# A change to a kernel

A Trainium2 kernel in Tile for eight cores. Each change is traced through the code before it is run; then its result is given, and at the end why.

## The inputs

From the reference program:

~~~python
D_MODEL = 1024
BATCH = 1
SEQ = 2048
DEPTH = 1
GRID_W = 64
CTX_LEN = 256
HEAD_DIM = 64
ATT_W = D_MODEL // 2
NA_HEADS = ATT_W // HEAD_DIM
NA_ROWS_MAX = 8
NA_COLS = 16
NA_QCOLS = 16
SG_W = D_MODEL // 4
SG_GROUPS = 4
SG_CHUNK = 128
CV_W = D_MODEL // 4
CV_GROUPS = 4
CV_KERNEL = 31
MIX_W = ATT_W + SG_W + CV_W
N_IN = 3 * ATT_W + 2 * SG_W + 2 * CV_W
D_FF = 256 * ((8 * D_MODEL // 3 + 255) // 256)
FFN_KERNEL = 3
EPS = 1e-6
NEG_INF = -1e30
kernel_name = "hybrid_natten_gmlp_conformer_dit"
_drawn_inputs = setup_float32
def setup_float32(seed: int = 0) -> dict:
    key = jax.random.key(0)
    ks = jax.random.split(key, 24)
    D = D_MODEL
    def n(k, shape, s):
        return jax.random.normal(k, shape, jnp.float32) * s
    return {
        "x": n(ks[0], (BATCH, SEQ, D), 1.0),
        "c": n(ks[1], (BATCH, D), 1.0),
        "ctx": n(ks[2], (BATCH, CTX_LEN, D), 1.0),
        "c_ctx": n(ks[3], (D,), 1.0),
        "ada_w": n(ks[4], (DEPTH, D, 6 * D), 0.5 * D ** -0.5),
        "ada_b": n(ks[5], (DEPTH, 6 * D), 0.02),
        "norm1_g": 1.0 + n(ks[6], (DEPTH, D), 0.05),
        "w_in": n(ks[7], (DEPTH, D, N_IN), D ** -0.5),
        "na_rpb": n(ks[8], (DEPTH, NA_HEADS, 2 * NA_ROWS_MAX - 1, 2 * NA_COLS - 1), 0.5),
        "sg_norm_g": 1.0 + n(ks[9], (DEPTH, SG_W), 0.05),
        "sg_norm_b": n(ks[10], (DEPTH, SG_W), 0.02),
        "sg_w": n(ks[11], (DEPTH, SG_GROUPS, SG_CHUNK, SG_CHUNK), SG_CHUNK ** -0.5),
        "sg_b": 1.0 + n(ks[12], (DEPTH, SG_GROUPS, SG_CHUNK), 0.1),
        "cv_w": n(ks[13], (DEPTH, CV_KERNEL, CV_W), CV_KERNEL ** -0.5),
        "cv_b": n(ks[14], (DEPTH, CV_W), 0.02),
        "cv_norm_g": 1.0 + n(ks[15], (DEPTH, CV_W), 0.05),
        "cv_norm_b": n(ks[16], (DEPTH, CV_W), 0.02),
        "w_out": n(ks[17], (DEPTH, MIX_W, D), MIX_W ** -0.5),
        "norm2_g": 1.0 + n(ks[18], (DEPTH, D), 0.05),
        "ffn_w_up": n(ks[19], (DEPTH, D, 2 * D_FF), D ** -0.5),
        "ffn_conv_w": n(ks[20], (DEPTH, FFN_KERNEL, D_FF), FFN_KERNEL ** -0.5),
        "ffn_conv_b": n(ks[21], (DEPTH, D_FF), 0.02),
        "ffn_w_down": n(ks[22], (DEPTH, D_FF, D), D_FF ** -0.5),
        "final_norm_g": 1.0 + n(ks[23], (D,), 0.05),
    }
def setup_float32(seed=0):
    import zlib
    import numpy as np
    out = dict(_drawn_inputs(seed))
    spreads = {}
    factors = {'ctx': 3.263,
     'norm1_g': 4.757,
     'na_rpb': 7.868,
     'sg_norm_g': 8.0,
     'sg_norm_b': 22.964,
     'sg_b': 5.053,
     'cv_b': 48.034,
     'cv_norm_g': 51.378,
     'cv_norm_b': 174.631,
     'norm2_g': 3.609,
     'ffn_conv_b': 26.999}
    for name, (base, spread) in spreads.items():
        noise = np.random.default_rng([zlib.crc32(name.encode()), seed]).standard_normal(out[name].shape)
        drawn = base * np.exp(spread * noise) if base else spread * noise
        out[name] = __import__('jax').numpy.asarray(drawn.astype(out[name].dtype))
    for name, factor in factors.items():
        out[name] = (out[name] * factor).astype(out[name].dtype)
    return out
def setup_inputs():
    return {k: jnp.asarray(v).astype(jnp.bfloat16) for k, v in setup_float32(0).items()}
~~~

## The kernel

This version passes the check below. Parts that the changes do not touch are left out, as marked.

~~~python
import contextlib
import numpy as np
import ml_dtypes
import concourse.bass as bass
import concourse.tile as tile
from concourse import mybir
from concourse.libnrt import (
    PhysicalAddress,
    get_dma_mask_from_physical,
    logical_to_physical_core_id,
)
F32 = mybir.dt.float32
BF = mybir.dt.bfloat16
ACT = mybir.ActivationFunctionType
ALU = mybir.AluOpType
AX = mybir.AxisListType
ALL = ("core_a", "core_b", "hbm")
NC8 = [list(range(8))]
HS = 664
def input_shard_spec():
    return {
        "ctx": (None, ALL, None),
    }
# ... lines 24 to 36 left out
def _edge_table():
    e = np.ones((8, 128, 2), np.float32)
    e[0, :, 0] = 0.0
    e[7, :, 1] = 0.0
    return e
def _peer(arm, r):
    base = arm.logical - arm.logical % 8
    ph = logical_to_physical_core_id(base + r, arm.node_id_4, trn_type="TRN2")
    return PhysicalAddress.from_phys(ph, node_id=arm.node_id_4), get_dma_mask_from_physical(
        arm.pa.phys, ph
    )
def _pick(mask, n):
    es = [e for e in range(16) if mask >> e & 1][:n]
    assert len(es) == n, (hex(mask), n)
    return sum(1 << e for e in es)
def _two_masks(m1, m2):
    if bin(m1).count("1") <= bin(m2).count("1"):
        a = _pick(m1, 8)
        b = _pick(m2 & ~a, 8)
    else:
        b = _pick(m2, 8)
        a = _pick(m1 & ~b, 8)
    return a, b
def kernel(tc, ins, outs):
    nc = tc.nc
# ... lines 62 to 64 left out
    ENG = mybir.EngineType
# ... lines 66 to 68 left out
    tab_d = nc.dram_tensor("rpb_tab", [32 * (8 * HS + 1)], BF)
    vd = nc.dram_tensor("v_rows", [768, 520], BF)
    outbuf = nc.dram_tensor("outbuf", [8, 256, 1024], BF)
    es = contextlib.ExitStack()
    with es:
        es.enter_context(tc.manual_schedule(engines={ENG.Pool, ENG.SP}))
        cp = es.enter_context(tc.sbuf_pool(name="const", bufs=1))
        AR = es.enter_context(tc.sbuf_pool(name="arena", bufs=1))
        tp = es.enter_context(tc.sbuf_pool(name="tmp", bufs=2))
        class Region:
            def __init__(self, base, size):
                self.cur, self.end = base, base + size
            def tile(self, shape, dt=BF, name="t"):
                n = int(np.prod(shape[1:])) * mybir.dt.size(dt)
                n = (n + 31) // 32 * 32
                off = self.cur
                self.cur += n
                assert self.cur <= self.end, (name, self.cur, self.end)
                return AR.tile(shape, dt, name=name, offset=off)
        def tmp(n=256, dt=F32):
            return tp.tile([128, 288], F32, tag="f", name="ftmp", bufs=6)[:, 0:n]
        K = 1024
        w_in = Region(0, 40 * K).tile([128, 8, 2560], BF, name="w_in")
        w_out = Region(40 * K, 16 * K).tile([128, 8, 1024], BF, name="w_out")
        diag = Region(64 * K, 16 * K).tile([128, 62, 128], BF, name="diag")
        ada2 = Region(80 * K, 8 * K).tile([128, 8, 512], BF, name="ada2")
        EA = Region(88 * K, 20 * K)
        A = Region(109 * K, 40 * K)
        mod_a1 = cp.tile([128, 8, 4], F32, name="mod_a1")
        mod_a2 = cp.tile([128, 8, 4], F32, name="mod_a2")
        kvc = cp.tile([128, 8, 8, 32], BF, name="kvc")
        kall = cp.tile([128, 3, 4, 256], BF, name="kall")
        eprev = cp.tile([128, 8], BF, name="eprev")
        enext = cp.tile([128, 8], BF, name="enext")
# ... lines 103 to 114 left out
        rowsc = cp.tile([16, 128], BF, name="rowsc")
        rows0 = cp.tile([64, 128], BF, name="rows0")
        ident = cp.tile([128, 128], BF, name="ident")
        act.dma_start(out=rowsc[0:8], in_=ins["c"][0].rearrange("(a b) -> a b", b=128))
        act.dma_start(out=rowsc[8:16], in_=ins["c_ctx"][:].rearrange("(a b) -> a b", b=128))
        act.dma_start(out=ident[:], in_=ident_d[:, :])
        xs = EA.tile([128, 2, 1024], BF, name="xs")
        xh = EA.tile([64, 1024], BF, name="xh")
        ada1 = EA.tile([128, 8, 256], BF, name="ada1")
        ada_src = ins["ada_w"][0].rearrange("(k p) c -> p k c", p=128)
        def load_x(j):
            sp.dma_start(out=xs[:, j, :], in_=x2d[bass.ds(spid * 256 + 128 * j, 128), :])
        def load_ada1(k):
            sp.dma_start(out=ada1[:, k : k + 4], in_=ada_src[:, k : k + 4, bass.ds(spid * 256, 256)])
# ... lines 129 to 138 left out
        rows2 = cp.tile([62, 128], BF, name="rows2")
        sp.dma_start(out=rows2[:], in_=ins["cv_w"][0].rearrange("k (a b) -> (k a) b", b=128))
        tb = A.tile([8, HS], BF, name="tb")
# ... lines 142 to 146 left out
        def load_win(lo):
            for k in range(8):
                sp.dma_start(out=w_in[:, k, lo : lo + 512], in_=win_src[:, k, lo : lo + 512])
# ... lines 150 to 156 left out
        mask = A.tile([128, 2, 480], BF, name="mask")
# ... lines 158 to 161 left out
        biash = [A.tile([128, 8, 736], BF, name=f"bias{i}") for i in range(2)]
        def load_bias(half):
            for rq in range(4):
                off = 32 + (3 - rq) * 40 + (7 if half else 15)
                sp.dma_start(
                    out=biash[half][
                        rq * 32 : rq * 32 + 32, :, half * 256 : half * 256 + 480
                    ],
                    in_=bass.AP(tab_d, off, [[8 * HS, 32], [HS, 8], [1, 480]]),
                )
# ... lines 172 to 174 left out
        rows1 = cp.tile([102, 128], BF, name="rows1")
# ... lines 176 to 183 left out
        sgw = A.tile([128, 4, 128], BF, name="sgw")
        sp.dma_start(out=sgw[:], in_=ins["sg_w"][0].rearrange("g p q -> p g q"))
        sng = A.tile([128, 256], BF, name="sng")
        snb = A.tile([128, 256], BF, name="snb")
        sp.dma_start(out=sng[:], in_=ins["sg_norm_g"][0:1, :].partition_broadcast(128))
        sp.dma_start(out=snb[:], in_=ins["sg_norm_b"][0:1, :].partition_broadcast(128))
        edge = cp.tile([128, 2], F32, name="edge")
        sp.dma_start(out=edge[:], in_=edge_d[bass.ds(spid, 1), :, :].rearrange("o p c -> (o p) c"))
        eps = cp.tile([128, 1], F32, name="eps")
        dve.memset(eps[:], 1e-6)
        junk = cp.tile([128, 1], F32, name="junk")
        act.activation(junk[:], eps[:], ACT.Tanh)
        ones = cp.tile([128, 128], BF, name="ones")
        dve.memset(ones[:], 1.0)
        bd = cp.tile([128, 128], BF, name="bd")
        dve.memset(bd[:], 0.0)
        dve.memset(bd[0:64, 0:64], 1.0 / 64)
        dve.memset(bd[64:128, 64:128], 1.0 / 64)
        nhalf = cp.tile([128, 1], F32, name="nhalf")
        dve.memset(nhalf[:], -0.5)
        onesf = cp.tile([128, 128], F32, name="onesf")
        dve.memset(onesf[:], 1.0)
        bd2 = cp.tile([128, 2], BF, name="bd2")
        dve.memset(bd2[:], 0.0)
        dve.memset(bd2[0:64, 0:1], 1.0 / 64)
        dve.memset(bd2[64:128, 1:2], 1.0 / 64)
        ss = cp.tile([128, 3], F32, name="ss")
        dve.memset(ss[:], 1.0)
        p1 = es.enter_context(contextlib.ExitStack())
        ps = p1.enter_context(tc.psum_pool(name="ps1", bufs=8))
        def mm_tile(shape, dt=F32, name="mm"):
            return ps.tile(shape, dt, tag="a", name=name, bufs=8)
        colsc = cp.tile([128, 16], F32, name="colsc")
        p0 = mm_tile([128, 16], BF)
        pe.transpose(p0[:], rowsc[:], ident[0:16, 0:16])
        dve.tensor_copy(out=colsc[:], in_=p0[:])
        th = cp.tile([128, 16], F32, name="th")
        act.activation(th[:], colsc[:], ACT.Tanh, scale=0.5)
        dve.scalar_tensor_tensor(
            out=th[:], in0=th[:], scalar=1.0, in1=colsc[:], op0=ALU.add, op1=ALU.mult
        )
        cs = cp.tile([128, 8, 2], BF, name="cs")
        dve.tensor_scalar(
            out=cs[:].rearrange("p k s -> p s k"),
            in0=th[:].rearrange("p (s k) -> p s k", s=2),
            scalar1=0.5, scalar2=None, op0=ALU.mult,
        )
        pm = mm_tile([128, 4])
        for i in range(2):
            for k in range(8):
# ... lines 234 to 237 left out
        mm1 = cp.tile([128, 4], F32, name="mm1")
        dve.tensor_copy(out=mm1[:], in_=pm[:])
        identf = cp.tile([128, 128], F32, name="identf")
        dve.tensor_copy(out=identf[:], in_=ident[:])
        xsq = EA.tile([128, 1024], BF, name="xsq")
        xsq2 = EA.tile([128, 1024], BF, name="xsq2")
        act.activation(xsq[:], xs[:, 0, :], ACT.Square, accum_out=ss[:, 0:1])
        dve.tensor_tensor_reduce(
            out=xsq2[:], in0=xs[:, 1, :], in1=xs[:, 1, :], scale=1.0, scalar=0.0, op0=ALU.mult,
            op1=ALU.add, accum_out=ss[:, 1:2],
        )
        act.activation(xsq[0:64, :], xh[:], ACT.Square, accum_out=ss[0:64, 2:3])
        dve.tensor_scalar(
            out=ss[:], in0=ss[:], scalar1=1.0 / 1024, scalar2=1e-6, op0=ALU.mult, op1=ALU.add
        )
        rs1 = cp.tile([128, 3], F32, name="rs1")
        qz = cp.tile([128, 8, 256], BF, name="qz")
# ... lines 255 to 262 left out
        xT = cp.tile([128, 8, 320], BF, name="xT")
# ... lines 264 to 286 left out
        RSb = EA.tile([128, 320], BF, name="RSb")
        act.copy(RSb[:], prs[:])
        xnT = EA.tile([128, 8, 320], BF, name="xnT")
# ... lines 290 to 294 left out
        cols0 = cp.tile([128, 64], F32, name="cols0")
# ... lines 296 to 298 left out
        cols2 = cp.tile([128, 62], F32, name="cols2")
# ... lines 300 to 302 left out
        mod1 = cp.tile([128, 16, 2], F32, name="mod1")
# ... lines 304 to 307 left out
        A1 = cp.tile([128, 8, 2], F32, name="A1")
# ... lines 309 to 313 left out
        hT = A.tile([128, 8, 320], BF, name="hT")
        for k in range(8):
# ... lines 316 to 319 left out
            if k % 4 == 3:
                act.activation(
                    hT[:, k, 0:288], xnT[:, k, 0:288], ACT.Identity, bias=mod1[:, k, 0:1],
                    scale=A1[:, k, 0:1],
                )
            else:
                dve.tensor_scalar(
                    out=hT[:, k, 0:288], in0=xnT[:, k, 0:288], scalar1=A1[:, k, 0:1],
                    scalar2=mod1[:, k, 0:1], op0=ALU.mult, op1=ALU.add,
                )
        def winmm(p, col, lo, hi):
            for k in range(8):
                pe.matmul(
                    p, lhsT=w_in[:, k, col : col + 128], rhs=hT[:, k, lo:hi],
                    start=(k == 0), stop=(k == 7),
                )
        kvc_m = A.tile([128, 8, 32], BF, name="kvc_m")
        pc = mm_tile([128, 8, 32])
        for t in range(8):
            winmm(pc[:, t, :], 512 + t * 128, 288, 320)
# ... lines 340 to 344 left out
        vown = cp.tile([128, 2, 520], BF, name="vown")
        dve.memset(vown[:], 1.0)
        for t in range(4):
            p = mm_tile([128, 256])
            winmm(p[:], 512 + t * 128, 0, 256)
            if t % 2 == 0:
                dve.tensor_copy(out=kall[:, 1, t, :], in_=p[:])
            else:
                act.copy(kall[:, 1, t, :], p[:])
        for j in range(2):
            p = mm_tile([128, 512])
            for k in range(8):
                pe.matmul(
# ... lines 358 to 360 left out
            o_ = vown[:, j, :].rearrange("p (h e) -> p h e", e=65)
            i_ = p[:].rearrange("p (h e) -> p h e", e=64)
            dve.tensor_copy(out=o_[:, 0:4, 0:64], in_=i_[:, 0:4])
            act.copy(o_[:, 4:8, 0:64], i_[:, 4:8])
        for i in range(62):
            dve.tensor_scalar(
                out=diag[:, i, :], in0=ident[:], scalar1=cols2[:, i : i + 1], scalar2=None,
                op0=ALU.mult,
            )
        def neighbours(sem, to_prev, to_next):
            for arm in tc.SwitchCoreId([ENG.Pool], n=256):
                r = arm.logical % 8
                pp, m1 = _peer(arm, (r + 7) % 8)
                pn, m2 = _peer(arm, (r + 1) % 8)
                a, b = _two_masks(m1, m2)
                trs = []
                for m, pa_, lst in ((a, pp, to_prev), (b, pn, to_next)):
                    for src, dst in lst:
                        sub = _pick(m, 8 // len(lst))
                        m &= ~sub
                        trs.append(
                            bass.RemoteDMATransfer(
                                dma_engine_mask=sub, srcs=[src],
                                dsts=[bass.Dst(dst, rid=pa_.rid, pnc=pa_.pnc, write_sem=sem.sem)],
                            )
                        )
                cc.remote_dma_fused(trs)
        def vdv(i):
            return vd[256 * i : 256 * i + 256, :].rearrange("(j p) f -> p j f", p=128)
        EB = Region(88 * K, 21 * K)
        PTs = [EB.tile([128, 6, 128], BF, name=f"PT{i}") for i in range(3)]
        Pb = [EB.tile([128, 744], BF, name=f"P{i}") for i in range(3)]
        vL = [EB.tile([128, 4, 520], BF, name=f"vL{i}") for i in range(2)]
        for pb in Pb:
            pool.memset(pb[:, 736:744], 0.0)
        sp.dma_start(out=vdv(1), in_=vown[:])
# ... lines 397 to 403 left out
        def load_v(half):
            for g in range(4):
                sp.dma_start(
                    out=vL[half][0:120, g, :],
                    in_=bass.AP(
                        vd, (192 * g + 24 * half) * 520, [[64 * 520, 3], [520, 40], [1, 520]]
                    ),
                )
# ... lines 412 to 418 left out
        sgb = A.tile([128, 2, 128], BF, name="sgb")
# ... lines 420 to 430 left out
        def load_up(i):
            w = Region(up_off[i] * K, 8 * K).tile([128, 2, 8, 256], BF, name=f"w_up{i}")
            for s in (1, 0):
                for k in range(0, 8, 2):
                    sp.dma_start(
                        out=w[:, s, k : k + 2],
                        in_=up_src[:, k : k + 2, s * 2816 + i * 256 : s * 2816 + i * 256 + 256],
                    )
            w_up[i] = w
# ... lines 440 to 454 left out
        vc = cp.tile([128, 2, 520], BF, name="vc")
        dve.memset(vc[:], 1.0)
        kc_v = kvc[:].rearrange("p t r c -> p t (r c)")
        uT = A.tile([128, 2, 256], BF, name="uT")
        for t in range(2):
            p = mm_tile([128, 256])
            winmm(p[:], 1536 + t * 128, 0, 256)
            act.activation(uT[:, t, :], p[:], ACT.Gelu_apprx_tanh)
        vn = A.tile([128, 2, 256], BF, name="vn")
        for j in range(2):
            p = mm_tile([128, 256])
            for k in range(8):
                pe.matmul(
# ... lines 468 to 472 left out
            st = tp.tile([128, 6], F32, name="st", bufs=2)
            dve.bn_stats(st[:], gv)
            ag = tp.tile([128, 2], F32, name="ag", bufs=2)
            dve.bn_aggr(ag[:], st[:])
            dve.tensor_scalar(
                out=ag[:, 1:2], in0=ag[:, 1:2], scalar1=1e-6, scalar2=None, op0=ALU.add
            )
            rv = tp.tile([128, 1], F32, name="rv", bufs=2)
            pool.tensor_tensor(out=rv[:], in0=ag[:, 1:2], in1=nhalf[:], op=ALU.pow)
            gb = tp.tile([128, 256], BF, name="gb", bufs=2)
            dve.tensor_scalar(
                out=gb[:], in0=gv, scalar1=ag[:, 0:1], scalar2=rv[:], op0=ALU.subtract,
                op1=ALU.mult,
            )
            dve.tensor_tensor(out=gb[:], in0=gb[:], in1=sng[:], op=ALU.mult)
            dve.tensor_tensor(out=vn[:, j, :], in0=gb[:], in1=snb[:], op=ALU.add)
        for half in range(2):
            pv_ = mm_tile([128, 4, 128], BF)
            for t in range(4):
                pe.transpose(pv_[:, t, :], kc_v[:, 4 + t, half * 128 : half * 128 + 128], ident[:])
            dve.tensor_copy(
                out=vc[:, half, :].rearrange("p (h e) -> p h e", e=65)[:, :, 0:64],
                in_=pv_[:].rearrange("p t (s e) -> p (t s) e", e=64),
            )
        cols1 = cp.tile([128, 102], F32, name="cols1")
        p1_ = mm_tile([128, 102], BF)
        pe.transpose(p1_[:], rows1[:], ident[0:102, 0:102])
        dve.tensor_copy(out=cols1[:], in_=p1_[:])
        wsT = A.tile([128, 4, 128], BF, name="wsT")
        p3 = mm_tile([128, 4, 128], BF)
        for g in range(4):
            pe.transpose(p3[:, g, :], sgw[:, g, :], ident[:])
        dve.tensor_copy(out=wsT[:], in_=p3[:])
        hc = A.tile([128, 2, 288], BF, name="hc")
        fs = {}
        def f_gate(t):
            pg = mm_tile([128, 288])
            winmm(pg[:], 2304 + t * 128, 0, 288)
            sg_ = tmp(288)
            act.activation(sg_, pg[:], ACT.Tanh, scale=0.5)
            fs["sg"] = sg_
        def f_a(t):
            pa = mm_tile([128, 288])
            winmm(pa[:], 2048 + t * 128, 0, 288)
            sg_ = fs["sg"]
            for lo, hi, o in ((0, 256, 16), (256, 272, 0), (272, 288, 272)):
                dve.scalar_tensor_tensor(
                    out=hc[:, t, o : o + hi - lo], in0=sg_[:, lo:hi], scalar=1.0, in1=pa[:, lo:hi],
                    op0=ALU.add, op1=ALU.mult,
                )
            dve.tensor_scalar(
                out=hc[:, t, 0:16], in0=hc[:, t, 0:16], scalar1=edge[:, 0:1], scalar2=None,
                op0=ALU.mult,
            )
            dve.tensor_scalar(
                out=hc[:, t, 272:288], in0=hc[:, t, 272:288], scalar1=edge[:, 1:2], scalar2=None,
                op0=ALU.mult,
            )
        def f_mod2():
            pm2 = mm_tile([128, 4])
            for i in range(4):
                for k in range(8):
# ... lines 535 to 538 left out
            mm2 = cp.tile([128, 4], F32, name="mm2")
# ... lines 540 to 549 left out
        p2x = es.enter_context(contextlib.ExitStack())
        ps2 = p2x.enter_context(tc.psum_pool(name="ps2", bufs=1, reuse_waits="tile"))
        mixT = cp.tile([128, 8, 256], BF, name="mixT")
        def fill_tile(shape, dt=F32, name="fl"):
            return ps2.tile(shape, dt, tag="a", name=name, bufs=2)
        st_ = {}
        def unit_a(n):
            half, h = n // 8, n % 8
            c0 = 24 * half
            lo, cx, s0_ = (512, 256, 256) if half else (32, 512, 32)
            t = h // 2
            S = ps2.tile([128, 1024], F32, tag="S", name="S", bufs=2)
            lhs = qz[:, h, half * 128 : half * 128 + 128]
            for i in range(3):
                pe.matmul(
                    S[:, lo + 160 * i : lo + 160 * i + 160], lhsT=lhs,
                    rhs=kall[:, i, t, :].rearrange("p (r c) -> p r c", c=64)[:, :, c0 : c0 + 40],
                    start=True, stop=True,
                )
            pe.matmul(S[:, cx : cx + 256], lhsT=lhs, rhs=kc_v[:, t, :], start=True, stop=True)
            mn = tp.tile([128, 1], F32, name="mn", bufs=4)
            dve.tensor_tensor_reduce(
                out=S[:, s0_ : s0_ + 736], in0=S[:, s0_ : s0_ + 736],
                in1=biash[half][:, h, :], scale=1.0,
                scalar=3e38, op0=ALU.add, op1=ALU.min, accum_out=mn[:],
            )
            P = Pb[n % 3]
            act.activation(P[:, 0:736], S[:, s0_ : s0_ + 736], ACT.Exp, bias=mn[:], scale=-1.0)
            st_[n] = P
        def unit_b(n):
            P = st_.pop(n)
            half = n // 8
            l0, x0 = (256, 0) if half else (0, 480)
            pT = ps2.tile([128, 6, 128], BF, tag="pT", name="pT", bufs=1)
            for i in range(6):
                o = l0 + 120 * i if i < 4 else x0 + 128 * (i - 4)
                pe.transpose(pT[:, i, :], P[:, o : o + 128], ident[:])
            PT = PTs[n % 3]
            if n % 4 == 2:
                act.copy(PT[:], pT[:])
            else:
                dve.tensor_copy(out=PT[:], in_=pT[:])
            st_[n] = PT
        def unit_c(n):
            half, h = n // 8, n % 8
            if h % 4 == 0:
                st_["oq"] = ps2.tile([128, 4, 65], F32, tag="oq", name="oq", bufs=1)
            oq = st_["oq"]
            PT = st_.pop(n)
            for i in range(6):
                kk = 120 if i < 4 else 128
                vt = vL[half][0:120, i] if i < 4 else vc[:, i - 4]
                pe.matmul(
                    oq[:, h % 4, :], lhsT=PT[0:kk, i, :], rhs=vt[:, h * 65 : h * 65 + 65],
                    start=(i == 0), stop=(i == 5),
                )
            if h % 4 == 3:
                att = tp.tile([128, 4, 64], BF, name="att", bufs=2)
                rc = tp.tile([128, 4], F32, name="rc", bufs=2)
                dve.reciprocal(rc[:], oq[:, :, 64])
                dve.tensor_tensor(
                    out=att[:], in0=oq[:, :, 0:64],
                    in1=rc[:].unsqueeze(2).broadcast_to([128, 4, 64]), op=ALU.mult,
                )
                st_["att"] = att
        def unit_d(n):
            half, h = n // 8, n % 8
            att = st_.pop("att")
            pA = fill_tile([128, 2, 128], BF, name="pA")
            for i in range(2):
                pe.transpose(
                    pA[:, i, :], att[:, 2 * i : 2 * i + 2, :].rearrange("p h e -> p (h e)"), ident[:]
                )
            t0_ = h // 4 * 2
            act.copy(
                mixT[:, t0_ : t0_ + 2, :].rearrange("p t (r c) -> p t r c", c=64)[
                    :, :, :, half * 32 : half * 32 + 32
                ],
                pA[:].rearrange("p t (r c) -> p t r c", c=32),
            )
        yc = EB.tile([128, 2, 256], F32, name="yc")
        ycb = EB.tile([128, 2, 256], BF, name="ycb")
        def f_conv(t, part):
            if part == 0:
                fs["cv"] = fill_tile([128, 256])
            p = fs["cv"]
            for i in range(part * 4, min(31, part * 4 + 4)):
                pe.matmul(
                    p[:], lhsT=diag[:, 2 * i + t, :], rhs=hc[:, t, 1 + i : 257 + i],
                    start=(i == 0), stop=(i == 30),
                )
            if part < 7:
                return None
            def ev():
                act.activation(yc[:, t, :], p[:], ACT.Identity, bias=cols1[:, t : t + 1])
                dve.tensor_scalar(
                    out=ycb[:, t, :], in0=p[:], scalar1=cols1[:, t : t + 1], scalar2=None, op0=ALU.add
                )
            return ev
        def f_sgu(t):
            p = fill_tile([128, 2, 128])
            for j in range(2):
                for g in range(2):
                    pe.matmul(
                        p[g * 64 : g * 64 + 64, j, :],
                        lhsT=vn[:, j, (2 * t + g) * 64 : (2 * t + g) * 64 + 64],
                        rhs=wsT[:, 2 * t + g, :], start=True, stop=True,
                    )
            def ev():
                mx = tmp()
                dve.tensor_tensor(
                    out=mx.rearrange("p (a b) -> p a b", a=2), in0=p[:],
                    in1=sgb[:, t, :].unsqueeze(1).broadcast_to([128, 2, 128]), op=ALU.add,
                )
                pool.tensor_tensor(out=mixT[:, 4 + t, :], in0=mx, in1=uT[:, t, :], op=ALU.mult)
            return ev
        rsx = Region(109 * K, K).tile([128, 2, 4, 64], BF, name="rsx")
        tt = A.tile([128, 2, 256], BF, name="tt")
        vr = cp.tile([128, 2, 4], F32, name="vr")
        def f_gln1(t):
            p = fill_tile([128, 256])
            pe.matmul(p[:], lhsT=bd[:], rhs=ycb[:, t, :], start=True, stop=True)
            def ev():
                dve.tensor_tensor(out=yc[:, t, :], in0=yc[:, t, :], in1=p[:], op=ALU.subtract)
                def ev2():
                    act.activation(ycb[:, t, :], yc[:, t, :], ACT.Square)
                return ev2
            return ev
        def f_gln2(t):
            p = fill_tile([128, 2, 2])
            for j in range(2):
                pe.matmul(
                    p[:, j, :], lhsT=ycb[:, t, j * 128 : j * 128 + 128], rhs=bd2[:], start=True,
                    stop=True,
                )
            def ev():
                dve.tensor_scalar(
                    out=vr[:, t, :], in0=p[:].rearrange("p a b -> p (a b)"), scalar1=1e-6,
                    scalar2=None, op0=ALU.add,
                )
                pool.tensor_tensor(
                    out=vr[:, t, :], in0=vr[:, t, :], in1=nhalf[:].broadcast_to([128, 4]), op=ALU.pow
                )
                pool.tensor_copy(
                    out=rsx[:, t], in_=vr[:, t, :].unsqueeze(2).broadcast_to([128, 4, 64])
                )
            return ev
        def f_gln3(t):
            p = fill_tile([128, 2, 128])
            rv_ = rsx[:, t].rearrange("p (a g) e -> p a (g e)", g=2)
            for a in range(2):
                pe.matmul(p[:, a, :], lhsT=rv_[:, a, :], rhs=ident[:], start=True, stop=True)
            def ev():
                dve.tensor_tensor(
                    out=yc[:, t, :], in0=yc[:, t, :], in1=p[:].rearrange("p a c -> p (a c)"),
                    op=ALU.mult,
                )
                pool.tensor_scalar(
                    out=yc[:, t, :], in0=yc[:, t, :], scalar1=cvh[:, t : 1 + t],
                    scalar2=cvh[:, 2 + t : 3 + t], op0=ALU.mult, op1=ALU.add,
                )
                return ev2
            def ev2():
                return ev3
            def ev3():
                act.activation(tt[:, t, :], yc[:, t, :], ACT.Tanh)
                return ev4
            def ev4():
                dve.scalar_tensor_tensor(
                    out=mixT[:, 6 + t, :], in0=tt[:, t, :], scalar=1.0, in1=yc[:, t, :], op0=ALU.add,
                    op1=ALU.mult,
                )
            return ev
        Breg = Region(88 * K, 61 * K)
        mod2 = cp.tile([128, 32], F32, name="mod2")
        A2 = cp.tile([128, 8], F32, name="A2")
        x1T = Region(149 * K, 8 * K).tile([128, 8, 256], F32, name="x1T")
        sq2 = Region(157 * K, 4 * K).tile([128, 8, 256], BF, name="sq2")
        cvh = cp.tile([128, 4], F32, name="cvh")
        dve.tensor_scalar(out=cvh[:], in0=cols1[:, 2:6], scalar1=0.5, scalar2=None, op0=ALU.mult)
        def f_mod2b():
            dve.tensor_tensor(
                out=mod2[:], in0=mod_a2[:].rearrange("p r c -> p (r c)"), in1=cols0[:, 16:48],
                op=ALU.add,
            )
            dve.scalar_tensor_tensor(
                out=A2[:], in0=mod2[:, 16:24], scalar=1.0, in1=cols0[:, 56:64], op0=ALU.add,
                op1=ALU.mult,
            )
        def hv(ap, half):
            return ap.rearrange("p (r a c) -> p a r c", a=2, c=32)[:, half]
        def hc_(ap):
            return ap.rearrange("p (r c) -> p r c", c=32)
        def wout(half, t, alloc):
            p = alloc([128, 128], name="W")
            for n, k in enumerate((4, 5, 6, 7, 0, 1, 2, 3)):
                pe.matmul(
                    p[:], lhsT=w_out[:, k, t * 128 : t * 128 + 128], rhs=hv(mixT[:, k, :], half),
                    start=(n == 0), stop=(n == 7),
                )
            def ev():
                dve.scalar_tensor_tensor(
                    out=hv(x1T[:, t, :], half), in0=hc_(p[:]), scalar=mod2[:, t : t + 1],
                    in1=hv(xT[:, t, 0:256], half), op0=ALU.mult, op1=ALU.add,
                )
                return ev2
            def ev2():
                act.activation(
                    hc_(sq2[:, t, half * 128 : half * 128 + 128]), hv(x1T[:, t, :], half), ACT.Square
                )
            return ev
        h2 = Region(161 * K, 5 * K).tile([128, 8, 258], BF, name="h2")
        def norm2_a(half, alloc):
            p = alloc([128, 1], name="N2")
            for t in range(8):
                pe.matmul(
                    p[:], lhsT=sq2[:, t, half * 128 : half * 128 + 128], rhs=ones[:, 0:1],
                    start=(t == 0), stop=(t == 7),
                )
            v2 = tp.tile([128, 1], F32, name="v2", bufs=2)
            dve.tensor_scalar(
                out=v2[:], in0=p[:], scalar1=1.0 / 1024, scalar2=1e-6, op0=ALU.mult, op1=ALU.add
            )
            pool.tensor_tensor(out=v2[:], in0=v2[:], in1=nhalf[:], op=ALU.pow)
            fs["v2"] = v2
        def norm2_b(half, alloc):
            dg = tmp(128)
            dve.tensor_scalar(out=dg, in0=identf[:], scalar1=fs["v2"][:], scalar2=None, op0=ALU.mult)
            rs2 = alloc([128, 128], name="R2")
            pe.matmul(rs2[:], lhsT=onesf[:], rhs=dg, start=True, stop=True)
            return lambda t: norm2_t(half, rs2, t)
        def norm2_t(half, rs2, t):
            ht = tmp(128)
            dve.scalar_tensor_tensor(
                out=hc_(ht), in0=hv(x1T[:, t, :], half), scalar=A2[:, t : t + 1], in1=hc_(rs2[:]),
                op0=ALU.mult, op1=ALU.mult,
            )
            act.activation(
                hv(h2[:, t, 1:257], half), hc_(ht), ACT.Identity, bias=mod2[:, 8 + t : 9 + t]
            )
        for h in range(8):
            pool.tensor_tensor(
                out=biash[1][:, h, 256:736], in0=biash[1][:, h, 256:736], in1=mask[:, 1], op=ALU.add
            )
        fill = [lambda c=c: f_conv(0, c) for c in range(8)]
        fill += [
            lambda: f_conv(1, 0), lambda: f_conv(1, 1), lambda: f_gln1(0), lambda: f_conv(1, 2),
            lambda: f_conv(1, 3), lambda: f_conv(1, 4), lambda: f_gln2(0), lambda: f_conv(1, 5),
            lambda: f_conv(1, 6), lambda: f_conv(1, 7), lambda: f_sgu(0), lambda: f_gln3(0),
            lambda: f_gln1(1), lambda: f_sgu(1), lambda: f_mod2b(), lambda: f_gln2(1),
            lambda: None, lambda: None, lambda: None, lambda: f_gln3(1), lambda: None, lambda: None,
            lambda: None, lambda: None,
        ] + [lambda t=t: wout(0, t, fill_tile) for t in range(8)]
        fill = iter(fill)
        pend = []
        def nf():
            g = next(fill, None)
            new = []
            if g is not None:
                new.append(g())
            for e in pend:
                new.append(e())
            pend[:] = [e for e in new if e is not None]
        mtx = tc.manual_schedule(engines={ENG.PE, ENG.DVE, ENG.Activation, ENG.Pool, ENG.SP})
        mtx.__enter__()
        unit_a(0)
        unit_a(1)
        for n in range(17):
            if n < 14:
                unit_a(n + 2)
            nf()
            if n < 16:
                unit_b(n)
            if n % 4 == 1 and n > 1:
                unit_d(n - 2)
            nf()
            if n:
                unit_c(n - 1)
        nf()
        unit_d(15)
        while pend:
            nf()
        rest = list(fill)
        assert not rest
        p2x.close()
        for i in range(1, 9):
            load_up(i)
        hff = Breg.tile([128, 22, 256], BF, name="hff")
        dn_src = ins["ffn_w_down"][0].rearrange("(f p) c -> p f c", p=128)
        w_dn = {}
        def load_dn(i, reg):
            w = reg.tile([128, 2, 1024], BF, name=f"w_dn{i}")
            for f in range(2):
                sp.dma_start(out=w[:, f, :], in_=dn_src[:, 2 * i + f, :])
            w_dn[i] = w
        for i in range(11):
            load_dn(i, Breg)
        p3x = es.enter_context(contextlib.ExitStack())
        ps3 = p3x.enter_context(tc.psum_pool(name="ps3", bufs=8, reuse_waits="tile"))
        def pb_tile(shape, dt=F32, name="pb"):
            return ps3.tile(shape, dt, tag="a", name=name, bufs=8)
        NU = 8
        Us = {}
        def up_half(half, f0, f1):
            for f in range(f0, f1):
                if f % 2 == 0 and half == 0:
                    Us[f // 2] = pb_tile([128, 2, 256], name="U2")
                p = Us[f // 2]
                for k in range(8):
                    pe.matmul(
                        hv(p[:, f % 2, :], half),
                        lhsT=w_up[f // 2][:, 1, k, (f % 2) * 128 : (f % 2) * 128 + 128],
                        rhs=hv(h2[:, k, 1:257], half), start=(k == 0), stop=(k == 7),
                    )
        for t in range(8):
            fill = iter([lambda: wout(1, t, pb_tile)])
            nf()
            if t == 0:
                norm2_a(0, pb_tile)
# ... lines 869 to 872 left out
        fill = iter([])
# ... lines 874 to 886 left out
        esrc = cp.tile([128, 2, 8], BF, name="esrc")
        dve.tensor_copy(out=esrc[:, 0, :], in_=h2[:, :, 1])
        dve.tensor_copy(out=esrc[:, 1, :], in_=h2[:, :, 256])
        neighbours(s_e, [(esrc[:, 0, :], enext[:])], [(esrc[:, 1, :], eprev[:])])
        cc.wait_inc(s_e, 16, acquire=[eprev[:], enext[:]])
# ... lines 892 to 894 left out
        dve.tensor_scalar(
            out=h2[:, :, 0], in0=eprev[:], scalar1=edge[:, 0:1], scalar2=None, op0=ALU.mult
        )
        dve.tensor_scalar(
            out=h2[:, :, 257], in0=enext[:], scalar1=edge[:, 1:2], scalar2=None, op0=ALU.mult
        )
        for f in range(22):
            w = w_up[f // 2]
            cw = (f % 2) * 128
            if f < NU:
                U = Us[f // 2][:, f % 2, :]
            else:
                Ut = pb_tile([128, 256], name="U")
                U = Ut[:]
                for k in range(8):
                    pe.matmul(
                        U, lhsT=w[:, 1, k, cw : cw + 128], rhs=h2[:, k, 1:257], start=(k == 0),
                        stop=(k == 7),
                    )
            G = pb_tile([128, 258], name="G")
            for k in range(8):
                pe.matmul(
                    G[:], lhsT=w[:, 0, k, cw : cw + 128], rhs=h2[:, k, :], start=(k == 0),
                    stop=(k == 7),
                )
            t0 = tmp()
            act.activation(
                t0, G[:, 0:256], ACT.Identity, scale=cols1[:, 28 + f : 29 + f],
                bias=cols1[:, 6 + f : 7 + f],
            )
            for kk in (1, 2):
                dve.scalar_tensor_tensor(
                    out=t0, in0=G[:, kk : kk + 256],
                    scalar=cols1[:, 28 + 22 * kk + f : 29 + 22 * kk + f], in1=t0, op0=ALU.mult,
                    op1=ALU.add,
                )
            s0 = tmp()
            act.activation(s0, t0, ACT.Silu)
            dve.tensor_tensor(out=hff[:, f, :], in0=U, in1=s0, op=ALU.mult)
        act.activation(junk[:], hff[:, 21, 0:1], ACT.Square)
        act.activation(junk[:], junk[:], ACT.Sqrt)
        RS = Region(157 * K, 4 * K)
        so = [s_o0, s_o1, s_o2]
        for q, (o, n) in enumerate(((0, 128), (128, 64), (192, 64))):
            pss = pb_tile([128, 1], name="pss")
            pt = pb_tile([128, 1024], BF, name="ptr")
            Ds = {}
            def down(t, lo, hi):
                if lo == 0:
                    Ds[t] = pb_tile([128, 128], name="D")
                for f in range(lo, hi):
                    pe.matmul(
                        Ds[t][:, 0:n], lhsT=w_dn[f // 2][:, f % 2, t * 128 : t * 128 + 128],
                        rhs=hff[:, f, o : o + n], start=(f == 0), stop=(f == 21),
                    )
            def post_a(t):
                x2 = tmp(n)
                dve.scalar_tensor_tensor(
                    out=x2, in0=Ds[t][:, 0:n], scalar=mod2[:, 24 + t : 25 + t],
                    in1=x1T[:, t, o : o + n], op0=ALU.mult, op1=ALU.add,
                )
                sqo = tp.tile([128, 128], BF, name="sqo", bufs=3)
                act.activation(sqo[:, 0:n], x2, ACT.Square)
                xg = tp.tile([128, 128], BF, name="xg", bufs=3)
                dve.tensor_scalar(
                    out=xg[:, 0:n], in0=x2, scalar1=cols1[:, 94 + t : 95 + t], scalar2=None,
                    op0=ALU.mult,
                )
                Ds[t] = (sqo, xg)
            def post_b(t):
                sqo, xg = Ds.pop(t)
                pe.transpose(pt[0:n, t * 128 : t * 128 + 128], xg[:, 0:n], ident[:])
                pe.matmul(
                    pss[0:n, :], lhsT=sqo[:, 0:n], rhs=ones[:, 0:1], start=(t == 0), stop=(t == 7)
                )
# ... lines 970 to 972 left out
            for t in range(8):
                down(t, 20 if q == 0 and t < 3 else 0, 22)
                post_a(t)
                if t:
                    post_b(t - 1)
            post_b(7)
            rso = tp.tile([128, 1], F32, name="rso", bufs=2)
            act.activation(rso[0:n], pss[0:n], ACT.Sqrt, bias=eps[0:n], scale=1.0 / 1024)
            dve.reciprocal(rso[0:n], rso[0:n])
            ob = RS.tile([128, 1024], BF, name="ob") if q < 2 else Region(4 * K, 2 * K).tile([128, 1024], BF, name="ob2")
# ... lines 983 to 1015 left out
~~~

## The check

Each version is built for the chip and then run in the instruction-level simulator with its race detector on. The run must end, and the outputs must be finite and agree with the reference within bounds. A version can fail by a data race, a semaphore race, a deadlock, NaN or inf, wrong values, a read of memory that it has not written, or a refusal by the build. The simulator fills memory that was never written with NaN and refuses most reads of bytes that still belong to an earlier tile. Tile gives a tile its slot at its first write; tiles of one tag take their slots in the order in which the code first writes them, while other ready work may be reordered; a deadlock over slots is found when the kernel is built.

## Change 1, to the kernel above

~~~diff
--- before.py
+++ after.py
@@ -93,7 +93,7 @@
         diag = Region(64 * K, 16 * K).tile([128, 62, 128], BF, name="diag")
         ada2 = Region(80 * K, 8 * K).tile([128, 8, 512], BF, name="ada2")
         EA = Region(88 * K, 20 * K)
-        A = Region(109 * K, 40 * K)
+        A = Region(108 * K, 40 * K)
         mod_a1 = cp.tile([128, 8, 4], F32, name="mod_a1")
         mod_a2 = cp.tile([128, 8, 4], F32, name="mod_a2")
         kvc = cp.tile([128, 8, 8, 32], BF, name="kvc")
@@ -199,6 +199,8 @@
         dve.memset(bd[:], 0.0)
         dve.memset(bd[0:64, 0:64], 1.0 / 64)
         dve.memset(bd[64:128, 64:128], 1.0 / 64)
+        cen = cp.tile([128, 128], BF, name="cen")
+        dve.tensor_tensor(out=cen[:], in0=ident[:], in1=bd[:], op=ALU.subtract)
         nhalf = cp.tile([128, 1], F32, name="nhalf")
         dve.memset(nhalf[:], -0.5)
         onesf = cp.tile([128, 128], F32, name="onesf")
@@ -364,7 +366,7 @@
             act.copy(o_[:, 4:8, 0:64], i_[:, 4:8])
         for i in range(62):
             dve.tensor_scalar(
-                out=diag[:, i, :], in0=ident[:], scalar1=cols2[:, i : i + 1], scalar2=None,
+                out=diag[:, i, :], in0=cen[:], scalar1=cols2[:, i : i + 1], scalar2=None,
                 op0=ALU.mult,
             )
         def neighbours(sem, to_prev, to_next):
@@ -387,7 +389,7 @@
                 cc.remote_dma_fused(trs)
         def vdv(i):
             return vd[256 * i : 256 * i + 256, :].rearrange("(j p) f -> p j f", p=128)
-        EB = Region(88 * K, 21 * K)
+        EB = Region(88 * K, 20 * K)
         PTs = [EB.tile([128, 6, 128], BF, name=f"PT{i}") for i in range(3)]
         Pb = [EB.tile([128, 744], BF, name=f"P{i}") for i in range(3)]
         vL = [EB.tile([128, 4, 520], BF, name=f"vL{i}") for i in range(2)]
@@ -498,6 +500,12 @@
         p1_ = mm_tile([128, 102], BF)
         pe.transpose(p1_[:], rows1[:], ident[0:102, 0:102])
         dve.tensor_copy(out=cols1[:], in_=p1_[:])
+        cvb = cp.tile([128, 2], BF, name="cvb")
+        dve.tensor_copy(out=cvb[:], in_=cols1[:, 0:2])
+        pcb = mm_tile([128, 2])
+        pe.matmul(pcb[:], lhsT=cen[:], rhs=cvb[:], start=True, stop=True)
+        cvc = cp.tile([128, 2], F32, name="cvc")
+        dve.tensor_copy(out=cvc[:], in_=pcb[:])
         wsT = A.tile([128, 4, 128], BF, name="wsT")
         p3 = mm_tile([128, 4, 128], BF)
         for g in range(4):
@@ -573,6 +581,11 @@
                 in1=biash[half][:, h, :], scale=1.0,
                 scalar=3e38, op0=ALU.add, op1=ALU.min, accum_out=mn[:],
             )
+            st_[n] = (S, mn)
+        def unit_e(n):
+            half = n // 8
+            s0_ = 256 if half else 32
+            S, mn = st_.pop(n)
             P = Pb[n % 3]
             act.activation(P[:, 0:736], S[:, s0_ : s0_ + 736], ACT.Exp, bias=mn[:], scale=-1.0)
             st_[n] = P
@@ -615,7 +628,7 @@
         def unit_d(n):
             half, h = n // 8, n % 8
             att = st_.pop("att")
-            pA = fill_tile([128, 2, 128], BF, name="pA")
+            pA = ps2.tile([128, 6, 128], BF, tag="pT", name="pA", bufs=1)[:, 0:2, :]
             for i in range(2):
                 pe.transpose(
                     pA[:, i, :], att[:, 2 * i : 2 * i + 2, :].rearrange("p h e -> p (h e)"), ident[:]
@@ -625,10 +638,10 @@
                 mixT[:, t0_ : t0_ + 2, :].rearrange("p t (r c) -> p t r c", c=64)[
                     :, :, :, half * 32 : half * 32 + 32
                 ],
-                pA[:].rearrange("p t (r c) -> p t r c", c=32),
+                pA.rearrange("p t (r c) -> p t r c", c=32),
             )
         yc = EB.tile([128, 2, 256], F32, name="yc")
-        ycb = EB.tile([128, 2, 256], BF, name="ycb")
+        ycb = Region(108 * K, K).tile([128, 2, 256], BF, name="ycb")
         def f_conv(t, part):
             if part == 0:
                 fs["cv"] = fill_tile([128, 256])
@@ -641,10 +654,8 @@
             if part < 7:
                 return None
             def ev():
-                act.activation(yc[:, t, :], p[:], ACT.Identity, bias=cols1[:, t : t + 1])
-                dve.tensor_scalar(
-                    out=ycb[:, t, :], in0=p[:], scalar1=cols1[:, t : t + 1], scalar2=None, op0=ALU.add
-                )
+                act.activation(ycb[:, t, :], p[:], ACT.Square, bias=cvc[:, t : t + 1])
+                act.activation(yc[:, t, :], p[:], ACT.Identity, bias=cvc[:, t : t + 1])
             return ev
         def f_sgu(t):
             p = fill_tile([128, 2, 128])
@@ -663,18 +674,9 @@
                 )
                 pool.tensor_tensor(out=mixT[:, 4 + t, :], in0=mx, in1=uT[:, t, :], op=ALU.mult)
             return ev
-        rsx = Region(109 * K, K).tile([128, 2, 4, 64], BF, name="rsx")
-        tt = A.tile([128, 2, 256], BF, name="tt")
+        rsx = A.tile([128, 2, 4, 64], BF, name="rsx")
+        tt = ycb
         vr = cp.tile([128, 2, 4], F32, name="vr")
-        def f_gln1(t):
-            p = fill_tile([128, 256])
-            pe.matmul(p[:], lhsT=bd[:], rhs=ycb[:, t, :], start=True, stop=True)
-            def ev():
-                dve.tensor_tensor(out=yc[:, t, :], in0=yc[:, t, :], in1=p[:], op=ALU.subtract)
-                def ev2():
-                    act.activation(ycb[:, t, :], yc[:, t, :], ACT.Square)
-                return ev2
-            return ev
         def f_gln2(t):
             p = fill_tile([128, 2, 2])
             for j in range(2):
@@ -720,11 +722,11 @@
                     op1=ALU.mult,
                 )
             return ev
-        Breg = Region(88 * K, 61 * K)
+        Breg = Region(88 * K, 60 * K)
         mod2 = cp.tile([128, 32], F32, name="mod2")
         A2 = cp.tile([128, 8], F32, name="A2")
-        x1T = Region(149 * K, 8 * K).tile([128, 8, 256], F32, name="x1T")
-        sq2 = Region(157 * K, 4 * K).tile([128, 8, 256], BF, name="sq2")
+        x1T = Region(148 * K, 8 * K).tile([128, 8, 256], F32, name="x1T")
+        sq2 = Region(156 * K, 4 * K).tile([128, 8, 256], BF, name="sq2")
         cvh = cp.tile([128, 4], F32, name="cvh")
         dve.tensor_scalar(out=cvh[:], in0=cols1[:, 2:6], scalar1=0.5, scalar2=None, op0=ALU.mult)
         def f_mod2b():
@@ -758,7 +760,7 @@
                     hc_(sq2[:, t, half * 128 : half * 128 + 128]), hv(x1T[:, t, :], half), ACT.Square
                 )
             return ev
-        h2 = Region(161 * K, 5 * K).tile([128, 8, 258], BF, name="h2")
+        h2 = Region(160 * K, 5 * K).tile([128, 8, 258], BF, name="h2")
         def norm2_a(half, alloc):
             p = alloc([128, 1], name="N2")
             for t in range(8):
@@ -792,13 +794,12 @@
                 out=biash[1][:, h, 256:736], in0=biash[1][:, h, 256:736], in1=mask[:, 1], op=ALU.add
             )
         fill = [lambda c=c: f_conv(0, c) for c in range(8)]
+        fill += [lambda c=c: f_conv(1, c) for c in range(3)]
         fill += [
-            lambda: f_conv(1, 0), lambda: f_conv(1, 1), lambda: f_gln1(0), lambda: f_conv(1, 2),
-            lambda: f_conv(1, 3), lambda: f_conv(1, 4), lambda: f_gln2(0), lambda: f_conv(1, 5),
-            lambda: f_conv(1, 6), lambda: f_conv(1, 7), lambda: f_sgu(0), lambda: f_gln3(0),
-            lambda: f_gln1(1), lambda: f_sgu(1), lambda: f_mod2b(), lambda: f_gln2(1),
-            lambda: None, lambda: None, lambda: None, lambda: f_gln3(1), lambda: None, lambda: None,
-            lambda: None, lambda: None,
+            lambda: f_gln2(0), lambda: f_conv(1, 3), lambda: f_conv(1, 4), lambda: f_conv(1, 5),
+            lambda: f_gln3(0), lambda: f_conv(1, 6), lambda: f_conv(1, 7), lambda: f_sgu(0),
+            lambda: f_sgu(1), lambda: f_gln2(1), lambda: f_mod2b(), lambda: f_gln3(1),
+            lambda: None,
         ] + [lambda t=t: wout(0, t, fill_tile) for t in range(8)]
         fill = iter(fill)
         pend = []
@@ -812,16 +813,21 @@
             pend[:] = [e for e in new if e is not None]
         mtx = tc.manual_schedule(engines={ENG.PE, ENG.DVE, ENG.Activation, ENG.Pool, ENG.SP})
         mtx.__enter__()
-        unit_a(0)
-        unit_a(1)
+        for n in range(2):
+            unit_a(n)
+            unit_e(n)
+        nf()
+        nf()
         for n in range(17):
             if n < 14:
                 unit_a(n + 2)
+            if n % 4 == 2 and n > 2:
+                unit_d(n - 3)
             nf()
             if n < 16:
                 unit_b(n)
-            if n % 4 == 1 and n > 1:
-                unit_d(n - 2)
+            if n < 14:
+                unit_e(n + 2)
             nf()
             if n:
                 unit_c(n - 1)
@@ -933,7 +939,7 @@
             dve.tensor_tensor(out=hff[:, f, :], in0=U, in1=s0, op=ALU.mult)
         act.activation(junk[:], hff[:, 21, 0:1], ACT.Square)
         act.activation(junk[:], junk[:], ACT.Sqrt)
-        RS = Region(157 * K, 4 * K)
+        RS = Region(156 * K, 4 * K)
         so = [s_o0, s_o1, s_o2]
         for q, (o, n) in enumerate(((0, 128), (128, 64), (192, 64))):
             pss = pb_tile([128, 1], name="pss")
~~~

### Trace

1. Hunks in order.
 - `A` moves from 109K to 108K, still 40K long.
 - New const tile `cen` = `ident` − `bd`.
 - `diag` is scaled from `cen` instead of `ident`.
 - `EB` shrinks from 21K to 20K.
 - New `cvb`, `pcb` (tag "a" of ps1) and `cvc`.
 - `unit_a` is split: it stores `(S, mn)`, and new `unit_e` does the Exp.
 - `pA` moves from tag "a" to tag "pT" of ps2.
 - `ycb` moves to 108K. The conv `ev` writes a Square and an Identity with `cvc`.
 - `rsx` goes into `A`, `tt` aliases `ycb`, and `f_gln1` is removed.
 - `Breg`, `x1T`, `sq2`, `h2` and `RS` each lose 1K of size or base.
 - The `fill` list is reordered, with fewer `lambda: None` entries.
 - The driver loop gains two early `nf()` calls, `unit_e`, and `unit_d(n - 3)` at n % 4 == 2.

2. Arena sums, in bytes.
 - `EA`: xs 4096, xh 2048, ada1 4096, xsq 2048, xsq2 2048, RSb 640, xnT 5120. The sum is 20096 of 20480.
 - `EB`: PT 3·1536 = 4608, P 3·1504 = 4512, vL 2·4160 = 8320, yc 2048. The sum is 19488 of 20480. With `ycb` inside it would be 20512, which explains the move.
 - `A`: tb 1344, mask 1920, bias 23552, sgw 1024, sng and snb 1024, hT 5120, kvc_m 512, sgb 512, uT 1024, vn 1024, wsT 1024, hc 1152, rsx 1024. The sum of the printed tiles is 40256 of 40960; `rsx` takes exactly the bytes that `tt` gave up.
 - `Breg`: hff 11264 plus 11·4096. The sum is 56320 of 61440.
 - `x1T` 148K–156K, `sq2` to 160K and `h2` from 160K do not overlap. The `up_off` values are left out and are not guessed at.

3. Does `ycb` at 108K hit live bytes? `tb` occupies 108K to 108K+1344, so the 1024 bytes of `ycb` lie inside `tb` alone. Before, `rsx` sat on `tb` in the same relation at 109K. `tb` is filled and used long before the conv phase, and Tile orders the new tile behind the release of the old one. No live read is lost.

4. `cen`. Both inputs are bf16 SBUF tiles starting at partition 0, so the Vector quadrant rule is met. `ident` comes from the earlier `act.dma_start(out=ident[:]...)`, and `bd` is complete after its three memsets. The diagonal 63/64 and the −1/64 entries are exact in bf16.
 `diag[k, m] = cen[k, m]·w[k]` as lhsT yields the sum over k of cen[k, m]·w[k]·h[k]. That is the conv minus its 64-channel mean, the task of the removed `f_gln1`. Rounding w·63/64 to bf16 costs about 2^-9 per tap, an ordinary bf16 error.

5. `cvb` and `cvc`. `dve.tensor_copy(out=cvb[:], in_=cols1[:, 0:2])` follows the write of `cols1`. `pcb` is [128, 2] fp32, one bank, from bf16 operands, and `cvc` is written before any conv `ev`. `cen` is symmetric, so this is the centred bias. The Square with bias `cvc` then gives squared deviations, and `f_gln2` averages them through `bd2`. The arithmetic is consistent.

6. `unit_e` and the slots.
 - Prologue: a(0), e(0), a(1), e(1).
 - n = 0: a(2) takes the S slot whose Exp e(0) is already issued; then b(0) and e(2).
 - n = 7: a(9), b(7), e(9), c(6).
 - n = 13: a(15) and e(15), the last of each.
 `st_[n]` holds in turn (S, mn), P and PT, each popped by the next unit. e(n+2) writes `Pb[(n+2)%3]`, last read by b(n−1) one trip earlier. `mn` with four buffers is ample.

7. `pA` in tag "pT", one buffer. d(3) runs at n = 6, after b(5), whose pT copy was issued at n = 5; b(6) then waits for `act.copy` of `pA`. There is no cycle. `att` is set by c(3) at n = 4 and taken at n = 6, before c(7) at n = 8. d(7) is at n = 10, d(11) at n = 14, and d(15) after the loop. Banks: 2 (a) + 4 (S) + 1 (pT) + 1 (oq) = 8.

8. Fill indices, new list.
 - 0–7 conv(0, ·); 8, 9, 10 conv(1, 0..2); 11 gln2(0); 12–14 conv(1, 3..5); 15 gln3(0); 16, 17 conv(1, 6..7).
 - 18 sgu(0); 19 sgu(1); 20 gln2(1); 21 mod2b; 22 gln3(1); 23 None; 24–31 wout(0, 0..7).
 Two `nf()` precede the loop, so trip n consumes indices 2+2n and 3+2n. In `nf`, `new.append(g())` comes first, then `for e in pend: new.append(e())`. A returned stage thus runs in the next `nf`, after that call's own fill item.

9. Group 0. The conv(0) `ev` runs at 8, before gln2(0) at 11. Its `ev` fills `rsx` at 12, before gln3(0) at 15. The gln3 stages run at 16, 17, 18 and 19, so `mixT[:, 6]` is written at 19. The tanh overwrites `ycb[:, 0]` at 18, after gln2(0) read it. All these come before 24.

10. Fill tiles, two slots from a free pool. conv(1) holds one from 8 until its `ev` at 18, while gln2(0) (11, read at 12), gln3(0) (15, read at 16) and sgu(0) (18) use the other in turn. sgu(1) at 19 takes the slot conv(1) released. This does not lock.

11. Group 1. conv(1, 7) is at 17 and its `ev` at 18; gln2(1) at 20 fills `rsx[:, 1]` at 21; gln3(1) is at 22. Is `mixT[:, 7]` written before `wout(0, 0)`?
 - nf 23: the item is None; `ev` runs (the `yc` multiply and the Pool affine) and returns `ev2`.
 - nf 24: `wout(0, 0)` is emitted first; then `ev2` only returns `ev3`.
 - nf 25: `wout(0, 1)`; then `ev3` does the Tanh.
 - nf 26: `wout(0, 2)`; then `ev4` writes `out=mixT[:, 6 + t, :]` with t = 1.
 `wout` reads `rhs=hv(mixT[:, k, :], half)` for k in (4, 5, 6, 7, 0, ...). So the matmuls with k = 7 of wout(0, 0), (0, 1) and (0, 2) precede the first write of `mixT[:, 7]`.

12. Cross-check with the old list: gln3(1) at 27, four None at 28–31, stages at 28, 29, 30 and 31, first `wout` at 32. The old spacing put `ev4` just before the first reader; the new list keeps one None of four.
 Could another write fill those bytes? `unit_d` writes t0_ = 0 or 2 and one more, so tiles 0–3; `f_sgu` writes 4 and 5; gln3(0) writes 6. None writes 7.
 Could the scheduler reorder? Dependencies follow the traced order, and PE, DVE and Activation are under `manual_schedule`. The later `ev4` becomes a write after a read, which is ordered, so this is no race.

13. Consequence. `mixT` is a const tile of a bufs=1 pool, so its seventh slice holds the simulator's NaN fill. The matmul adds NaN into PSUM for wout(0, 0). Its `ev` stores it in `x1T[:, 0]`, `sq2` squares it, and `norm2` spreads it over all channels of the first half's positions.

14. Forecast. Sizes, slots, centring and the split Exp hold. The certain fault is the read of unwritten `mixT[:, 7]` by the first three `wout` calls, on every schedule. It should show as NaN in the accumulation. The competing label is a read of never-written memory, which is its cause; since the tile is already partly written and the fill is NaN, a non-finite value is the likelier first report.

Verdict before the run: it produces NaN or inf (chance of passing: 3 in 100).

### Result

The version read memory that it had not written, or went out of bounds.

~~~text
concourse.bass_interp.WorkerFailure: Worker process crashed during simulation: 3 (exit code 1), 4 (exit code 1), 6 (exit code 1)
Worker 3 raised RuntimeError: Attempt to read data for sbuf tensor mixT_1099 (id: 94) accessed memory that's uninitialized
(The other workers' errors are in this exception's `raised`, and on stderr.)
~~~

## Trying a fix

Step 11 found this fault: the uninitialized read of `mixT_1099` in worker 3 is `mixT[:, 7]`, read from `nf` 24 and written by `ev4` at 26. The repair must delay the first `wout` to 27, so three more `None` entries are needed after `f_gln3(1)`.

~~~diff
--- before.py
+++ after.py
@@ -800,5 +800,5 @@
             lambda: f_gln3(0), lambda: f_conv(1, 6), lambda: f_conv(1, 7), lambda: f_sgu(0),
             lambda: f_sgu(1), lambda: f_gln2(1), lambda: f_mod2b(), lambda: f_gln3(1),
-            lambda: None,
+            lambda: None, lambda: None, lambda: None, lambda: None,
         ] + [lambda t=t: wout(0, t, fill_tile) for t in range(8)]
         fill = iter(fill)
~~~

The `wout` calls move to 27-34, after `ev4` at 26. The 35 items fit the 37 `nf` calls up to the one before `unit_d(15)`, so `rest` stays empty and the last `ev2` lands at 36. Tag "a" still has two slots, and no bytes are added. The remaining risk is a second fault that the stop hid: left-out `up_off` placements against the moved regions, or a bound on the values. Both look unlikely. Chance of passing: 88 in 100.

The patched version passed the check.

The run confirms that the three added `lambda: None` end the unwritten read and that nothing it hid fails; the patched version was not run on a chip. The patch cures the fault: three is the fewest entries that put `wout(0, 0)` behind `ev4`. It gives up three calls of lead for the `wout(0, ...)` items. Another order, with `f_gln2(1)` at 19, `f_sgu(1)` at 20, `f_gln3(1)` at 21 and `f_mod2b()` at 22, moves `ev4` to 25. That alone is not enough, since `wout(0, 0)` and `wout(0, 1)` would still run at 24 and 25 before it; two added `None` entries would be needed as well (not run).

## Why change 1 failed

The check decides the case: bytes must be written before a matmul reads them, and the simulator refuses the read itself. Tile orders a read behind writes already traced, not behind one traced later.

Before the change, the four `lambda: None` behind `f_gln3(1)` covered its four returned stages, one per call, and so protected these lines.

A chip would be harmed too (not run): by the code's order three `W` sums would use whatever the SBUF held there, giving wrong values unless those bytes happened to be right.

The trace in hindsight. The cause is right, but the reported symptom was not. Step 11 decided it, and its calls recount.

False: step 13, "The matmul adds NaN into PSUM"; the simulator refused the read itself, so no NaN reached `x1T`. False for the same reason: step 14, "a non-finite value is the likelier first report"; the first report was an uninitialized read. The partly written tile did not hide the unwritten slice. The verdict, "it produces NaN or inf", is false with them. A slip in step 13: `mixT[:, 7]` is the eighth slice of the tile, not "its seventh slice".

Step 12's old list recounts. The patched version, which changes only the `fill` list, settles the doubts over sizes, slots, `cen` and the split Exp as far as the simulator checks.

To carry over. When a fill list is reordered or shortened, count for each multi-stage item the call in which its last stage writes, with the queue's own item run before the pending stages, and check that the first reader's item comes later.
